# A change to a kernel

A Trainium2 kernel in raw Bass. Each change is traced through the code before it is run; then its result is given, and at the end why.

## The inputs

From the reference program:

~~~python
D_MODEL = 1024
BATCH = 1
SEQ = 512
DEPTH = 1
MIX_WIDTH = D_MODEL
CONV_WIDTH = D_MODEL // 2
CONV_GROUPS = 8
CONV_GROUP_DIM = CONV_WIDTH // CONV_GROUPS
CONV_KSIZE = 31
GMLP_WIDTH = MIX_WIDTH - CONV_WIDTH
GMLP_HEADS = 8
GMLP_HEAD_DIM = GMLP_WIDTH // GMLP_HEADS
CHUNK = 128
N_GROUPS = 4
EXPERTS_PER_GROUP = 8
N_EXPERTS = N_GROUPS * EXPERTS_PER_GROUP
TOP_K_INNER = 2
D_EXPERT = D_MODEL // 4
N_MOD = 6
EPS = 1e-6
kernel_name = "hybrid_conv_gmlp_hmoe_block"
_drawn_inputs = setup_inputs
def setup_inputs(seed: int = 0) -> dict:
    key = jax.random.key(seed)
    ks = jax.random.split(key, 24)
    f32 = jnp.float32
    L, D = DEPTH, D_MODEL
    n = lambda k, shape, s: jax.random.normal(k, shape, f32) * s
    return {
        "x": n(ks[0], (BATCH, SEQ, D), 1.0),
        "c": n(ks[1], (BATCH, D), 1.0),
        "w_ada": n(ks[2], (L, D, N_MOD * D), 0.5 * D ** -0.5),
        "b_ada": n(ks[3], (L, N_MOD * D), 0.01),
        "g_mix": 1.0 + n(ks[4], (L, D), 0.02),
        "w_in": n(ks[5], (L, D, 2 * MIX_WIDTH), D ** -0.5),
        "conv_w": n(ks[6], (L, CONV_KSIZE, CONV_WIDTH), CONV_KSIZE ** -0.5),
        "conv_b": n(ks[7], (L, CONV_WIDTH), 0.01),
        "conv_ln_g": 1.0 + n(ks[8], (L, CONV_GROUPS, CONV_GROUP_DIM), 0.02),
        "conv_ln_b": n(ks[9], (L, CONV_GROUPS, CONV_GROUP_DIM), 0.01),
        "sgu_ln_g": 1.0 + n(ks[10], (L, GMLP_HEADS, GMLP_HEAD_DIM), 0.02),
        "sgu_ln_b": n(ks[11], (L, GMLP_HEADS, GMLP_HEAD_DIM), 0.01),
        "sgu_w": n(ks[12], (L, GMLP_HEADS, CHUNK, CHUNK), CHUNK ** -0.5),
        "sgu_b": 1.0 + n(ks[13], (L, GMLP_HEADS, CHUNK), 0.1),
        "w_out": n(ks[14], (L, MIX_WIDTH, D), MIX_WIDTH ** -0.5),
        "g_ffn": 1.0 + n(ks[15], (L, D), 0.02),
        "w_coarse": n(ks[16], (L, D, N_GROUPS), D ** -0.5),
        "b_coarse": n(ks[17], (L, N_GROUPS), 0.01),
        "w_fine": n(ks[18], (L, N_GROUPS, D, EXPERTS_PER_GROUP), D ** -0.5),
        "b_fine": n(ks[19], (L, N_GROUPS, EXPERTS_PER_GROUP), 0.01),
        "w_gate": n(ks[20], (L, N_EXPERTS, D, D_EXPERT), D ** -0.5),
        "w_up": n(ks[21], (L, N_EXPERTS, D, D_EXPERT), D ** -0.5),
        "w_down": n(ks[22], (L, N_EXPERTS, D_EXPERT, D), D_EXPERT ** -0.5),
        "g_final": 1.0 + n(ks[23], (D,), 0.02),
    }
def setup_inputs(seed=0):
    import zlib
    import numpy as np
    out = dict(_drawn_inputs(seed))
    spreads = {}
    factors = {'b_ada': 4.465,
     'g_mix': 7.957,
     'conv_b': 8.0,
     'conv_ln_g': 8.0,
     'conv_ln_b': 64.0,
     'sgu_ln_g': 8.0,
     'sgu_ln_b': 8.0,
     'sgu_b': 3.194,
     'g_ffn': 5.961,
     'b_coarse': 8.0,
     'b_fine': 8.0,
     'g_final': 8.541}
    for name, (base, spread) in spreads.items():
        noise = np.random.default_rng([zlib.crc32(name.encode()), seed]).standard_normal(out[name].shape)
        drawn = base * np.exp(spread * noise) if base else spread * noise
        out[name] = __import__('jax').numpy.asarray(drawn.astype(out[name].dtype))
    for name, factor in factors.items():
        out[name] = (out[name] * factor).astype(out[name].dtype)
    return out
~~~

## The kernel

This version passes the check below. Parts that the changes do not touch are left out, as marked.

~~~python
from contextlib import ExitStack, contextmanager
import concourse.bass as bass
from concourse import mybir
P = 128
F32 = mybir.dt.float32
F16 = mybir.dt.float16
I32 = mybir.dt.int32
U32 = mybir.dt.uint32
ALU = mybir.AluOpType
ACT = mybir.ActivationFunctionType
AX_X = mybir.AxisListType.X
def build_block(nc, x, c, w_ada, b_ada, g_mix, w_in, conv_w, conv_b, conv_ln_g, conv_ln_b,
                sgu_ln_g, sgu_ln_b, sgu_w, sgu_b, w_out, g_ffn, w_coarse, b_coarse,
                w_fine, b_fine, w_gate, w_up, w_down, g_final, out):
    S, D = x.shape[1], x.shape[2]
    KC = D // P
    T = S // P
    CW = conv_w.shape[2]
    CT = CW // P
# ... lines 20 to 23 left out
    G = w_coarse.shape[2]
    EG = w_fine.shape[3]
    NE = G * EG
    DE = w_gate.shape[3]
    FC = DE // P
    NV = TAPS + 5 + 2
    HALF = D // 2
    SLOTS = 64
    NR = G + NE
    EPS = 1e-6
    RING = 6
    N_CONST = 6
    SLOT_W = 2 * KC * DE + FC * D
# ... lines 37 to 41 left out
    OOB = 2 * S * 2
    XG = 3
    assert (S, D, CW, HD, NE, DE, OOB) == (512, 1024, 512, 64, 32, 256, 2048)
    xn_rows = nc.dram_tensor("xn_rows", [S, D], F32).ap()
    y_rows = nc.dram_tensor("y_rows", [2 * 2 * S, HALF], F32).ap()
    with ExitStack() as ctx:
        def sb(name, shape, dt=F32):
            return ctx.enter_context(nc.sbuf_tensor(name, shape, dt))
        def sem(name):
            return ctx.enter_context(nc.semaphore(name))
        ps = ctx.enter_context(nc.psum_tensor("ps", [P, 8, HALF], F32))
        ring = sb("ring", [P, RING * SLOT_W])
        work = sb("work", [P, 12288])
        x_sb = sb("x_sb", [P, T, D])
        mod2 = sb("mod2", [P, HALF])
        ident = sb("ident", [P, P])
# ... lines 58 to 61 left out
        ones16 = sb("ones16", [P, P], F16)
# ... lines 63 to 74 left out
        tok_id = sb("tok_id", [P, T])
        stat = sb("stat", [P, 8, T])
        def ring_at(off, n):
            return ring[:, off:off + n]
# ... lines 79 to 81 left out
        bada_sb = ring_at(o, ROUNDS * HALF).rearrange("p (r n) -> p r n", r=ROUNDS)
        c_rep = ring_at(o + ROUNDS * HALF, KC * 32).rearrange("p (k m) -> p k m", k=KC)
        o = 2 * SLOT_W
        win_u = ring_at(o, KC * CW).rearrange("p (k n) -> p k n", k=KC)
        win_v = ring_at(o + 4096, KC * CW).rearrange("p (k n) -> p k n", k=KC)
        h_t = ring_at(o + 8192, KC * S).rearrange("p (k n) -> p k n", k=KC)
        o = 4 * SLOT_W
        win_a = ring_at(o, KC * CW).rearrange("p (k n) -> p k n", k=KC)
        win_g = ring_at(o + 4096, KC * CW).rearrange("p (k n) -> p k n", k=KC)
        y_pad = ring_at(o + 8192, CT * (S + PAD)).rearrange("p (i n) -> p i n", i=CT)
        v_sb = ring_at(o, T * CW).rearrange("p (t n) -> p t n", t=T)
        v_t = ring_at(o + 2048, CT * S).rearrange("p (i n) -> p i n", i=CT)
        w_sgu_t = ring_at(o + 4096, HEADS * P).rearrange("p (h n) -> p h n", h=HEADS)
        ln_sq = ring_at(o + 5120, S)
# ... lines 96 to 102 stand in the diff
        xn = work[:, 0:4096].rearrange("p (t n) -> p t n", t=T)
        sig = work[:, 4096:5120].rearrange("p (b n) -> p b n", b=2)
        w_sgu_raw = work[:, 5120:6144].rearrange("p (h n) -> p h n", h=HEADS)
        conv_raw = work[0:NV, 6144:6656]
        fine_raw = work[:, 6656:6912].rearrange("p (g k e) -> p g k e", g=G, k=KC)
        coarse_raw = work[:, 6912:6944].rearrange("p (k g) -> p k g", k=KC)
        tri = work[:, 6944:7072]
        mod01 = work[:, 0:2 * HALF].rearrange("p (r n) -> p r n", r=2)
        xg = work[:, 0:XG * D].rearrange("p (b k n) -> p b k n", b=XG, k=KC)
        xt = work[:, 3072:4096].rearrange("p (b k n) -> p b k n", b=2, k=KC)
# ... lines 113 to 116 left out
        picks = work[:, 5888:6400].bitcast(F16).rearrange("p (b t n) -> p b t n", b=2, t=T)
        o = [6400]
        def rt(n, dt=F32):
            a = work[:, o[0]:o[0] + n]
            o[0] += n
            return a if dt == F32 else a.bitcast(dt)
        coarse8 = rt(T * 8).rearrange("p (t n) -> p t n", t=T)
        top_c = rt(T * 8).rearrange("p (t n) -> p t n", t=T)
        top_ci = rt(T * 8, U32).rearrange("p (t n) -> p t n", t=T)
        c_exp = rt(T * 8).rearrange("p (t n) -> p t n", t=T)
        neg_max = rt(T)
        p_grp = rt(T)
        grp = rt(T)
        grp_hot = rt(T * G).rearrange("p (t g) -> p t g", t=T)
        fine_m = rt(T * NE).rearrange("p (t g e) -> p t g e", t=T, g=G)
        fine_s = rt(T * EG).rearrange("p (t e) -> p t e", t=T)
        top_f = rt(T * 8).rearrange("p (t n) -> p t n", t=T)
        top_fi = rt(T * 8, U32).rearrange("p (t n) -> p t n", t=T)
        gate_k = rt(2 * T).rearrange("p (k t) -> p k t", k=2)
        expert_k = rt(2 * T).rearrange("p (k t) -> p k t", k=2)
        e_diff = rt(T)
        hot0 = rt(T * NE).rearrange("p (t e) -> p t e", t=T)
# ... lines 139 to 145 stand in the diff
        block_info = rt(2 * NE, I32).rearrange("p (v e) -> p v e", v=2)
        row_idx_x = rt(2, U32)
        xg_x = rt(D).rearrange("p (k n) -> p k n", k=KC)
        xt_x = rt(KC * SLOTS).rearrange("p (k n) -> p k n", k=KC)
        gate_act_x, hid_x, hid_t_x = rt(P), rt(P), rt(P)
        y_exp_x = rt(HALF)
        picks_x = rt(T * P // 2, F16).rearrange("p (t n) -> p t n", t=T)
        assert o[0] <= 12288
        y_back = ring_at(0, T * 2 * D).rearrange("p (t k h n) -> p t k h n", t=T, k=2, h=2)
        acc = ring_at(T * 2 * D, 2 * D).rearrange("p (b n) -> p b n", b=2)
        gt2b = ring_at(T * 2 * D + 2 * D, D)
        gfin = ring_at(T * 2 * D + 3 * D, D)
        sq_junk = ring_at(T * 2 * D + 4 * D, D)
# ... lines 159 to 168 left out
        expert_in = [sem(f"expert_in{r}") for r in range(RING)]
        pool_consts = sem("pool_consts")
        pool_order = sem("pool_order")
# ... lines 172 to 174 left out
        dve_order = sem("dve_order")
# ... lines 176 to 211 left out
        conv_out = sem("conv_out")
        sgu_mixed = sem("sgu_mixed")
        sgu_out = sem("sgu_out")
        mix_done = sem("mix_done")
        x2_ready = sem("x2_ready")
# ... lines 217 to 223 stand in the diff
        h2_act = sem("h2_act")
        logits_done = sem("logits_done")
        logits_ready = sem("logits_ready")
        neg_max_ready = sem("neg_max_ready")
        c_exp_ready = sem("c_exp_ready")
        diff_ready = sem("diff_ready")
# ... lines 230 to 235 stand in the diff
        rows_ready = sem("rows_ready")
        gathered = [sem(f"gathered{b}") for b in range(XG)]
        xg_turned = sem("xg_turned")
        xt_ready = sem("xt_ready")
# ... lines 240 to 282 left out
        gate_dram = w_gate.rearrange("l e (p k) f -> (l e) p (k f)", k=KC)
        up_dram = w_up.rearrange("l e (p k) f -> (l e) p (k f)", k=KC)
# ... lines 285 to 301 stand in the diff
            blocks = eng.value_load(block_info[0:1, 0, bass.ds(e, 1)], min_val=0, max_val=S // SLOTS)
            with eng.If(blocks > 1):
                before = eng.value_load(block_info[0:1, 1, bass.ds(e, 1)], min_val=0, max_val=2 * S // SLOTS)
                with eng.Fori(1, blocks) as j:
                    yield before + j - 1
        @block.sync
        def _(sp):
            for t in range(T):
                sp.dma_start(x_sb[:, t, :], x_rows[t]).then_inc(x_in[t], 16)
            def ada_unit(n):
                b = n % ADA_BUFS
                if n >= ADA_BUFS:
                    sp.wait_ge(ada_used, n - ADA_BUFS + 1)
                r, k = n // KC, n % KC
                sp.dma_start(ada_buf(b), ada_v[:, k, r * ROUND:(r + 1) * ROUND]).then_inc(ada_in[b], 16)
            for n in range(KC):
                ada_unit(n)
            for q, dst, first in ((0, win_a, 0), (1, win_g, CW), (3, win_v, 3 * CW), (2, win_u, 2 * CW)):
                sp.dma_start(dst, win_dram[:, :, first:first + CW]).then_inc(win_in[q], 16)
            for n in range(KC, ROUNDS * KC):
                ada_unit(n)
            sp.wait_ge(z_done, 2 * CT)
            for h in range(HEADS):
                rows = slice(HD * (h % 2), HD * (h % 2) + HD)
                sp.dma_start(sgu_b_row[rows, h // 2, :], sgu_b[0, h:h + 1, :].to_broadcast([HD, P])
                             ).then_inc(sgu_rows_in, 16)
            sp.wait_ge(glu_ready, CT)
            sp.wait_ge(sgu_w_ready, 2)
            sp.wait_ge(router_packed, 1)
            sp.wait_ge(gt1_spread, 2)
            sp.wait_ge(mod_cols_in[0], 32)
            sp.dma_start(wout_sb, wout_dram).then_inc(wout_in, 16)
            sp.wait_ge(ada_used, ROUNDS * KC)
            sp.wait_ge(mod_rows_ready, ROUNDS)
            load_expert(sp, 0, 0, expert_in[0])
            load_expert(sp, 1, 1, expert_in[1])
            sp.wait_ge(z_done, 2 * CT + CT + T)
            load_expert(sp, 2, 2, expert_in[2])
            load_expert(sp, 3, 3, expert_in[3])
# ... lines 341 to 351 stand in the diff
                    sp.wait_ge(down_done, RING * i + r + 1)
                    load_expert(sp, e, r, expert_in[r])
            for e in range(NE - NE % RING, NE):
                sp.wait_ge(down_done, e - RING + 1)
                load_expert(sp, e, e % RING, expert_in[e % RING])
            sp.wait_ge(all_scattered, 1)
            back = y_rows.rearrange("(h k t p) n -> t k p h n", h=2, k=2, p=P)
            for t in range(T):
                for k in range(2):
                    sp.dma_start(y_back[:, t, k], back[t, k]).then_inc(y_in[t], 16)
            for t in range(T):
                sp.wait_ge(out_ready, t + 1)
                sp.dma_start(out_rows[t], x_sb[:, t, :]).then_inc(out_stored, 16)
            sp.wait_ge(out_stored, 16 * T)
        @block.gpsimd
        def _(pool):
            done = [0]
            def link(ins):
                ins.then_inc(pool_order, 1)
                done[0] += 1
                pool.wait_ge(pool_order, done[0])
            link(pool.memset(eps_col[:], EPS))
            link(pool.memset(ident[:], 1.0))
            pool.affine_select(out=ident[:], in_=ident[:], compare_op=ALU.is_equal, fill=0.0, base=0,
                               pattern=[[1, P]], channel_multiplier=-1).then_inc(norm_ready, 1)
            pool.memset(bada_sb, 0.0).then_inc(bada_zero, 1)
            pool.wait_ge(bada_zero, 1)
            bada_v = b_ada.rearrange("l (r q n) -> l r q n", q=4, n=HALF)
# ... lines 380 to 386 left out
            link(pool.affine_select(out=tri, in_=tri, compare_op=ALU.is_ge, fill=0.0, base=0,
                                    pattern=[[1, P]], channel_multiplier=-1))
            link(pool.memset(ones16[:], 1.0))
            link(pool.affine_select(out=before16[:], in_=ones16[:], compare_op=ALU.is_gt, fill=0.0, base=0,
                                    pattern=[[1, P]], channel_multiplier=-1))
            slot_i = slot_iota[:].bitcast(I32)
# ... lines 393 to 399 stand in the diff
            pool.memset(y_pad[:, :, 0:PAD], 0.0).then_inc(pool_consts, 1)
            pool.wait_ge(consts_in, 16 * N_CONST)
            link(pool.tensor_copy(w_router[:, :, 0:G], coarse_raw))
            for g in range(G):
                copied = pool.tensor_copy(w_router[:, :, G + g * EG:G + (g + 1) * EG], fine_raw[:, g])
# ... lines 405 to 410 stand in the diff
                    pool.wait_ge(xg_turned, e - XG + 1)
                pool.sem_inc(pool_go, 1)
                pool.indirect_dma_start(
                    xg[0:SLOTS, b3].rearrange("p k n -> p (k n)"), None, xn_rows,
                    bass.IndirectOffsetOnAxis(row_idx[0:SLOTS, b6, 0:1], 0),
                    bounds_check=S - 1, oob_is_err=False).then_inc(gathered[b3], 16)
            def scatter(e, b2, b6):
                pool.wait_ge(y_ready, e + 1)
                pool.sem_inc(pool_go, 1)
# ... lines 420 to 429 stand in the diff
                    pool.sem_inc(pool_go, 1)
                    pool.indirect_dma_start(
                        xg_x[0:SLOTS].rearrange("p k n -> p (k n)"), None, xn_rows,
                        bass.IndirectOffsetOnAxis(row_idx_x[0:SLOTS, 0:1], 0),
                        bounds_check=S - 1, oob_is_err=False).then_inc(ov_gathered, 16)
                    pool.wait_ge(ov_y, n + 1)
                    pool.sem_inc(pool_go, 1)
                    pool.indirect_dma_start(
                        y_rows, bass.IndirectOffsetOnAxis(row_idx_x[:, 1:2], 0), y_exp_x, None,
                        bounds_check=4 * S - 1, oob_is_err=False).then_inc(ov_scattered, 16)
# ... lines 440 to 457 left out
            for b in range(2):
                pool.wait_ge(scattered[b], 16 * NE // 2)
            pool.sem_inc(all_scattered, 1)
        @block.scalar
        def _(act):
            done = [0]
            def link(ins):
                ins.then_inc(act_order, 1)
                done[0] += 1
                act.wait_ge(act_order, done[0])
# ... lines 468 to 473 left out
            ):
                act.dma_start(conv_raw[row:row + src.shape[0]], src).then_inc(rows_in, 16)
# ... lines 476 to 487 left out
            for t in range(T):
                act.wait_ge(x_in[t], 16)
                link(act.activation(xn[:, t, :], x_sb[:, t, :], ACT.Square, accum_out=stat[:, 0, t:t + 1]))
                act.activation(stat[:, 1, t:t + 1], stat[:, 0, t:t + 1], ACT.Sqrt, bias=eps_col[:],
                               scale=1.0 / D).then_inc(x_root, 1)
# ... lines 493 to 511 left out
            def ln_square(n):
# ... lines 513 to 515 left out
                act.activation(ln_sq, ln_yc[:, n % 2, :], ACT.Square).then_inc(ln_squared, 1)
# ... lines 517 to 529 left out
            for n in range(2 * CT, 4 * CT):
# ... lines 531 to 541 left out
                if 9 <= n < 11:
                    act.wait_ge(gt1_spread, n - 8)
                    act.copy(gt1b[:, (n - 9) * HALF:(n - 8) * HALF], ps[:, 7, :]).then_inc(gt1_ready, 1)
# ... lines 545 to 550 left out
                if n + 1 < 8:
                    ln_square(n + 1)
            for i in range(CT):
# ... lines 554 to 577 stand in the diff
                               accum_out=p_grp[:, t:t + 1]).then_inc(c_exp_ready, 1)
            act.wait_ge(diff_ready, 1)
            act.activation(e_diff, e_diff, ACT.Exp).then_inc(diff_exp, 1)
            def turn_out(dst, bank, used, at, got):
                act.wait_ge(used, at)
                for k in range(KC):
                    last = act.activation(dst[:, k, :], ps[:, bank, k * SLOTS:(k + 1) * SLOTS], ACT.Identity,
                                          bias=mod_col[:, 0, k:k + 1], scale=a2_col[:, k:k + 1])
                last.then_inc(got, 1)
            def silu(dst, bank, used, at, got):
                act.wait_ge(used, at)
                act.activation(dst, ps[:, bank, 0:P], ACT.Silu).then_inc(got, 1)
            def y_out(dst, bank, used, at, got):
                act.wait_ge(used, at)
                act.copy(dst, ps[:, bank, :]).then_inc(got, 1)
            def expert_step(e, b2, first, last):
                if not last:
                    if not first:
                        act.wait_ge(gate_up_done, e)
                    turn_out(xt[:, 1 - b2], 1 - b2, xg_turned, e + 2, xt_ready)
# ... lines 598 to 600 left out
                if not first:
                    y_out(y_exp[:, 1 - b2, :], 6 - b2, down_done, e, y_ready)
                with extra_blocks(act, e) as n:
# ... lines 604 to 611 stand in the diff
            with act.Fori(0, 4) as i:
                for r in range(RING):
                    e = 3 + RING * i + r
                    act.wait_ge(scattered[r % 2], 16 * (3 * i + r // 2 + 1))
                    expert_step(e, (1 + r) % 2, False, False)
            for e in range(3 + 4 * RING, NE + 1):
                act.wait_ge(scattered[(e - 3) % 2], 16 * ((e - 3) // 2 + 1))
                if e < NE:
                    expert_step(e, e % 2, False, e == NE - 1)
                else:
                    y_out(y_exp[:, 1, :], 6, down_done, NE, y_ready)
            act.wait_ge(down_done, NE)
            act.dma_start(gfin, g_final.rearrange("(o d) -> o d", o=1).to_broadcast([P, D])
# ... lines 625 to 627 left out
            act.copy(gt2b[:, HALF:D], ps[:, 1, :]).then_inc(gt2_ready, 1)
            for t in range(T):
# ... lines 630 to 632 left out
                act.activation(acc[:, t % 2, :], y_back[:, t, 0].rearrange("p h n -> p (h n)"), ACT.Copy,
                               scale=gate_k[:, 0, t:t + 1]).then_inc(y0_scaled, 1)
                act.wait_ge(x3_ready, t + 1)
                link(act.activation(sq_junk, x_sb[:, t, :], ACT.Square, accum_out=stat[:, 4, t:t + 1]))
                act.activation(stat[:, 5, t:t + 1], stat[:, 4, t:t + 1], ACT.Sqrt, bias=eps_col[:],
                               scale=1.0 / D).then_inc(x3_root, 1)
        @block.vector
        def _(dve):
            done = [0]
            def link(ins):
                ins.then_inc(dve_order, 1)
                done[0] += 1
                dve.wait_ge(dve_order, done[0])
            dve.wait_ge(c_act_ready, 1)
            dve.tensor_copy(c_rep, c_col[:].unsqueeze(2).to_broadcast([P, KC, 32])).then_inc(c_rep_ready, 1)
# ... lines 648 to 655 left out
            def mod_rows(r, rows, bank):
                dve.wait_ge(ada_used, KC * (r + 1))
                dve.tensor_tensor(rows, ps[:, bank, :], bada_sb[:, r, :], ALU.add).then_inc(mod_rows_ready, 1)
# ... lines 659 to 669 left out
            dve.scalar_tensor_tensor(a1_col[:].rearrange("p (h j) -> p h j", h=2),
                                     mod1_nat[:, 1, :].rearrange("p (h j) -> p h j", h=2), 1.0,
                                     conv_c[:, :, TAPS + 5:TAPS + 7].rearrange("p j h -> p h j"),
                                     ALU.add, ALU.mult).then_inc(a1_ready, 1)
            dve.wait_ge(a1_ready, 1)
            dve.wait_ge(xnt_ready_dve, KC // 2)
            for k in range(0, KC, 2):
                dve.tensor_scalar(h_t[:, k, :], h_t[:, k, :], a1_col[:, k:k + 1], mod1_nat[:, 0, k:k + 1],
                                  ALU.mult, ALU.add).then_inc(h_dve, 1)
# ... lines 679 to 699 left out
            def ln_centre(n):
                src = v_t[:, n, :] if n < CT else y_cat[:, n - CT, :]
                dve.wait_ge(ln_mean, n + 1)
                dve.tensor_tensor(ln_yc[:, n % 2, :], src, ps[:, 5, :], ALU.subtract).then_inc(ln_centred, 1)
            def ln_norm(n):
                dst = v_t[:, n, :] if n < CT else y_cat[:, n - CT, :]
                dve.wait_ge(ln_rooted, n + 1)
                dve.reciprocal(ln_root, ln_root).then_inc(ln_rstd, 1)
                dve.wait_ge(ln_rstd, n + 1)
                dve.tensor_tensor(dst, ln_yc[:, n % 2, :], ln_root, ALU.mult).then_inc(ln_normed, 1)
            def sgu_weights(j):
                dve.wait_ge(sgu_w_turned, j + 1)
                dve.tensor_tensor(w_sgu_t[:, 4 * j:4 * j + 4, :],
                                  ps[:, 7, :].rearrange("p (h n) -> p h n", h=4),
                                  tri.unsqueeze(1).to_broadcast([P, 4, P]), ALU.mult).then_inc(sgu_w_ready, 1)
# ... lines 715 to 740 left out
            for i in range(CT):
                dve.wait_ge(sgu_mixed, 1)
                dve.wait_ge(sgu_rows_in, 16 * HEADS)
                bank = ps[:, i, :].rearrange("p (c n) -> p c n", c=T)
# ... lines 745 to 753 left out
            dve.scalar_tensor_tensor(a2_col[:], mod_col[:, 1, :], 1.0, gffn_col[:], ALU.add, ALU.mult
                                     ).then_inc(a2_ready, 1)
            dve.wait_ge(gt1_ready, 2)
            def residual(t):
                for h in range(2):
                    bank = 2 * (t % 2) + h
                    cols = slice(h * HALF, (h + 1) * HALF)
                    dve.wait_ge(mix_done, 2 * t + h + 1)
                    link(dve.tensor_tensor(ps[:, bank, :], ps[:, bank, :], gt1b[:, cols], ALU.mult))
                    dve.tensor_tensor(x_sb[:, t, cols], x_sb[:, t, cols], ps[:, bank, :], ALU.add
                                      ).then_inc(x2_ready, 1)
# ... lines 765 to 771 stand in the diff
                dve.wait_ge(a2_ready, 1)
                for k in range(KC // 2):
                    dve.tensor_scalar(y_cat[:, k, t * P:(t + 1) * P], ps[:, 4 + k // 4, (k % 4) * P:(k % 4 + 1) * P],
                                      a2_col[:, k:k + 1], mod_col[:, 0, k:k + 1], ALU.mult, ALU.add
                                      ).then_inc(h2_dve, 1)
            def logits_out(t):
                dve.wait_ge(logits_done, t + 1)
                dve.tensor_tensor(logits[:, t, :], ps[:, 6 + t % 2, 0:NR], b_router[:], ALU.add
# ... lines 780 to 789 stand in the diff
            for t in range(T):
                last = dve.max(top_c[:, t, :], coarse8[:, t, :])
            link(last)
            dve.tensor_scalar(neg_max, top_c[:, :, 0], -1.0, None, ALU.mult).then_inc(neg_max_ready, 1)
# ... lines 794 to 802 stand in the diff
            link(last)
            link(dve.reduce_sum(fine_s, fine_m.rearrange("p t g e -> p t e g"), AX_X))
# ... lines 805 to 807 left out
            dve.tensor_tensor(e_diff, top_f[:, :, 1], top_f[:, :, 0], ALU.subtract).then_inc(diff_ready, 1)
            for t in range(T):
# ... lines 810 to 856 stand in the diff
                                  ALU.is_equal).then_inc(got, 1)
            def rows(dst, used, at, got):
                dve.wait_ge(used, at)
                dve.tensor_scalar(dst, ps[:, 7, 0:2], row_off[:], None, ALU.add).then_inc(got, 1)
            def hidden(dst, act_in, bank, used, at, got):
                dve.wait_ge(used, at)
                dve.tensor_tensor(dst, act_in, ps[:, bank, P:2 * P], ALU.mult).then_inc(got, 1)
# ... lines 864 to 866 left out
            def step(e, b2, b6, first, pick_next, rows_next):
# ... lines 868 to 878 left out
                with extra_blocks(dve, e) as n:
                    past = place[:, :, bass.ds(e, 1)]
                    dve.tensor_scalar(past, past, -float(SLOTS), None, ALU.add).then_inc(ov_place, 1)
                    dve.wait_ge(ov_place, n + 1)
                    pick(e, picks_x, ov_picks)
                    dve.wait_ge(ov_free, n + 1)
# ... lines 885 to 897 stand in the diff
                for r in range(RING):
                    dve.wait_ge(scattered[r % 2], 16 * (3 * i + r // 2 + 1))
                    step(3 + RING * i + r, (3 + r) % 2, (3 + r + AHEAD) % RING, False, True, True)
            for e in range(3 + 4 * RING, NE):
                if e + AHEAD < NE:
                    dve.wait_ge(scattered[(e - 3) % 2], 16 * ((e - 3) // 2 + 1))
                step(e, e % 2, (e + AHEAD) % RING, False, e + AHEAD + 1 < NE, e + AHEAD < NE)
            dve.wait_ge(gt2_ready, 1)
            dve.wait_ge(gfin_in, 16)
            for t in range(T):
                a = acc[:, t % 2, :]
                dve.wait_ge(y0_scaled, t + 1)
                link(dve.scalar_tensor_tensor(a, y_back[:, t, 1].rearrange("p h n -> p (h n)"),
                                              gate_k[:, 1, t:t + 1], a, ALU.mult, ALU.add))
                link(dve.tensor_tensor(a, a, gt2b, ALU.mult))
                dve.tensor_tensor(x_sb[:, t, :], x_sb[:, t, :], a, ALU.add).then_inc(x3_ready, 1)
                dve.wait_ge(x3_root, t + 1)
                link(dve.reciprocal(stat[:, 6, t:t + 1], stat[:, 5, t:t + 1]))
                dve.scalar_tensor_tensor(x_sb[:, t, :], x_sb[:, t, :], stat[:, 6, t:t + 1], gfin,
                                         ALU.mult, ALU.mult).then_inc(out_ready, 1)
        @block.tensor
        def _(pe):
# ... lines 920 to 948 left out
            def z_tile(n):
                bank = n % 4
# ... lines 951 to 1031 left out
            for ch in range(T):
                for h in range(HEADS):
                    last = pe.matmul(ps[HD * (h % 2):HD * (h % 2) + HD, h // 2, ch * P:(ch + 1) * P],
                                     v_sb[:, ch, h * HD:(h + 1) * HD], w_sgu_t[:, h, :], start=True, stop=True,
                                     skip_group_check=True)
            last.then_inc(sgu_mixed, 1)
            ln_mean_of(2 * CT - 2)
# ... lines 1039 to 1064 stand in the diff
                pe.wait_ge(h2_dve, KC // 2 * (t + 1))
                for k in range(KC):
                    last = pe.matmul(ps[:, 6 + t % 2, 0:NR], y_cat[:, k, t * P:(t + 1) * P],
                                     w_router[:, k, :], start=(k == 0), stop=(k == KC - 1), skip_group_check=True)
                last.then_inc(logits_done, 1)
# ... lines 1070 to 1089 stand in the diff
                                     row_vals[:, t, bass.ds(e, 1), :].rearrange("p o v -> p (o v)"),
                                     start=(t == 0), stop=(t == T - 1), skip_group_check=True)
                last.then_inc(got, 1)
            def turn(src, bank, got):
                pe.sem_inc(tokens_here, 1)
                for k in range(KC):
                    last = pe.transpose(ps[:, bank, k * SLOTS:(k + 1) * SLOTS], src[0:SLOTS, k, :],
                                        ident[0:SLOTS, 0:SLOTS])
                last.then_inc(got, 1)
            def gate_up(src, bank, slot, got):
                w = ring[:, slot * SLOT_W:slot * SLOT_W + GU_W].rearrange("p (g k f) -> p g k f", g=2, k=KC)
                for k in range(KC):
                    for j in range(2):
                        last = pe.matmul(ps[SLOTS * j:SLOTS * (j + 1), bank, 0:2 * P].rearrange(
# ... lines 1104 to 1106 left out
            def turn_hidden(src, got):
                pe.transpose(ps[:, 4, 0:P], src, ident[:]).then_inc(got, 1)
            def down(src, bank, slot, got):
                w = ring[:, slot * SLOT_W + GU_W:(slot + 1) * SLOT_W].rearrange("p (c n) -> p c n", c=FC)
                for f in range(FC):
                    for j in range(2):
                        last = pe.matmul(ps[SLOTS * j:SLOTS * (j + 1), bank, :], src[:, f * SLOTS:(f + 1) * SLOTS],
                                         w[:, f, j * HALF:(j + 1) * HALF], start=(f == 0), stop=(f == FC - 1),
                                         skip_group_check=True)
                last.then_inc(got, 1)
            def step(e, b2, slot, b3, tokens, weights, first, y_free, find, nxt):
# ... lines 1118 to 1121 left out
                if nxt:
                    if not first:
                        pe.wait_ge(xt_ready, e)
                    pe.wait_ge(gathered[b3], tokens)
                    turn(xg[:, b3], 1 - b2, xg_turned)
                pe.wait_ge(xt_ready, e + 1)
                if not first:
                    pe.wait_ge(hid_ready, e)
                pe.wait_ge(expert_in[slot], weights)
# ... lines 1131 to 1138 left out
                with extra_blocks(pe, e) as n:
# ... lines 1140 to 1147 left out
                    turn(xg_x, b2, ov_turned)
                    pe.wait_ge(ov_xt, n + 1)
                    gate_up(xt_x, 3 - b2, slot, ov_gate_up)
                    pe.wait_ge(ov_hid, n + 1)
                    turn_hidden(hid_x, ov_hid_turned)
                    pe.wait_ge(ov_hid_t, n + 1)
# ... lines 1154 to 1160 stand in the diff
                    pe.wait_ge(rows_ready, e)
# ... lines 1162 to 1167 stand in the diff
                for r in range(RING):
                    s = (3 + r) % RING
                    step(3 + RING * i + r, (1 + r) % 2, s, (4 + r) % XG, 16 * (2 * i + (4 + r) // XG + 1),
                         48 * (i + (3 + r) // RING + 1), False, True, True, True)
            for e in range(3 + 4 * RING, NE):
                step(e, e % 2, e % RING, (e + 1) % XG, 16 * ((e + 1) // XG + 1), 48 * (e // RING + 1),
                     False, True, e + AHEAD < NE, e + 1 < NE)
            pe.wait_ge(y_ready, NE - 2)
            pe.wait_ge(hid_t_ready, NE)
            down(hid_t[:, (NE - 1) % 2], 6, (NE - 1) % RING, down_done)
# ... lines 1178 to 1200 left out
~~~

## The check

Each version is built for the chip and then run in the instruction-level simulator with its race detector on. The run must end, and the outputs must be finite and agree with the reference within bounds. A version can fail by a data race, a semaphore race, a deadlock, NaN or inf, wrong values, a read of memory that it has not written, or a refusal by the build. The simulator fills memory that was never written with NaN and refuses most reads of bytes that still belong to an earlier tile.

## Change 1, to the kernel above

~~~diff
--- before.py
+++ after.py
@@ -96,7 +96,7 @@
         sgu_b_row = ring_at(o + 6144, CT * P).rearrange("p (i n) -> p i n", i=CT)
         ln_yc = ring_at(o + 6656, 2 * S).rearrange("p (b n) -> p b n", b=2)
         ln_root = ring_at(o + 7680, S)
-        xn2 = ring_at(o + 10240, D).rearrange("p (k n) -> p k n", k=KC)
+        xn2 = ring_at(o + 8192, 2 * D).rearrange("p (b k n) -> p b k n", b=2, k=KC)
         gt1b = ring_at(o + 11264, D)
         wout_sb = work[:, 0:8192].rearrange("p (m n) -> p m n", m=KC)
         y_cat = work[:, 8192:12288].rearrange("p (m n) -> p m n", m=KC)
@@ -139,7 +139,6 @@
         hot1 = rt(T * NE).rearrange("p (t e) -> p t e", t=T)
         place = rt(T * NE).rearrange("p (t e) -> p t e", t=T)
         hot16 = rt(T * NE // 2, F16).rearrange("p (t e) -> p t e", t=T)
-        pre16 = rt((T + 1) * NE // 2, F16).rearrange("p (t e) -> p t e", t=T + 1)
         row_vals = rt(T * NE, F16).rearrange("p (t e v) -> p t e v", t=T, v=2)
         row_idx = rt(2 * RING, U32).rearrange("p (b v) -> p b v", v=2)
         blocks_f = rt(2 * NE).rearrange("p (v e) -> p v e", v=2)
@@ -217,7 +216,7 @@
         x2_squared = sem("x2_squared")
         x2_root = sem("x2_root")
         xn2_ready = sem("xn2_ready")
-        xn2_stored = sem("xn2_stored")
+        xn2_stored = [sem(f"xn2_stored{b}") for b in range(2)]
         xn2_turned = sem("xn2_turned")
         a2_ready = sem("a2_ready")
         h2_dve = sem("h2_dve")
@@ -230,6 +229,8 @@
         diff_exp = sem("diff_exp")
         hot_ready = sem("hot_ready")
         counted = sem("counted")
+        rows_from = sem("rows_from")
+        places_ready = sem("places_ready")
         routed = sem("routed")
         picks_ready = sem("picks_ready")
         rows_found = sem("rows_found")
@@ -285,17 +286,12 @@
         down_dram = w_down.rearrange("l e (c p) n -> (l e) p c n", p=P)
         def col_of(v):
             return v.rearrange("l (p k) -> (l p) k", k=KC)
-        def load_gate_up(eng, e, slot, done):
+        def load_expert(eng, e, slot, done):
             base = ring[:, slot * SLOT_W:(slot + 1) * SLOT_W]
             eng.dma_start(base[:, 0:GU_W // 2], gate_dram[e]).then_inc(done, 16)
             eng.dma_start(base[:, GU_W // 2:GU_W], up_dram[e]).then_inc(done, 16)
-        def load_down(eng, e, slot, done):
-            base = ring[:, slot * SLOT_W:(slot + 1) * SLOT_W]
             eng.dma_start(base[:, GU_W:SLOT_W].rearrange("p (c n) -> p c n", c=FC),
                           down_dram[e]).then_inc(done, 16)
-        def load_expert(eng, e, slot, done):
-            load_gate_up(eng, e, slot, done)
-            load_down(eng, e, slot, done)
         block = ctx.enter_context(nc.Block())
         @contextmanager
         def extra_blocks(eng, e):
@@ -341,11 +337,11 @@
             sp.wait_ge(conv_out, CT)
             sp.wait_ge(sgu_out, CT)
             load_expert(sp, 4, 4, expert_in[4])
-            load_gate_up(sp, 5, 5, expert_in[5])
             sp.wait_ge(xn2_turned, T)
-            sp.wait_ge(xn2_stored, 16 * T)
+            for b in range(2):
+                sp.wait_ge(xn2_stored[b], 16 * T // 2)
             sp.wait_ge(x2_ready, 2 * T)
-            load_down(sp, 5, 5, expert_in[5])
+            load_expert(sp, 5, 5, expert_in[5])
             with sp.Fori(0, (NE - RING) // RING) as i:
                 for r in range(RING):
                     e = RING + RING * i + r
@@ -393,7 +389,7 @@
             link(pool.iota(slot_i, pattern=[[0, 2], [1, SLOTS]], base=0, channel_multiplier=0))
             link(pool.tensor_copy(slot_iota[:], slot_i))
             tok_i = tok_id[:].bitcast(I32)
-            link(pool.iota(tok_i, pattern=[[P, T]], base=0, channel_multiplier=1))
+            link(pool.iota(tok_i, pattern=[[P, T]], base=-OOB, channel_multiplier=1))
             link(pool.tensor_copy(tok_id[:], tok_i))
             link(pool.memset(row_off[0:SLOTS, :], float(OOB)))
             link(pool.memset(row_off[SLOTS:P, :], float(OOB + 2 * S)))
@@ -405,6 +401,12 @@
                 if g < G - 1:
                     link(copied)
             copied.then_inc(router_packed, 1)
+            pool.wait_ge(mix_done, 2 * T)
+            pool.tensor_copy(row_vals[:, :, :, 0], tok_id[:].unsqueeze(2).to_broadcast([P, T, NE])
+                             ).then_inc(rows_from, 1)
+            link(pool.memset(xg, 0.0))
+            pool.wait_ge(logits_done, T)
+            link(pool.memset(xg_x, 0.0))
             def gather(e, b3, b6, wait_buffer):
                 pool.wait_ge(rows_ready, e + 1)
                 if wait_buffer:
@@ -420,10 +422,12 @@
                 pool.indirect_dma_start(
                     y_rows, bass.IndirectOffsetOnAxis(row_idx[:, b6, 1:2], 0), y_exp[:, b2], None,
                     bounds_check=4 * S - 1, oob_is_err=False).then_inc(scattered[b2], 16)
-            pool.wait_ge(xn2_stored, 16 * T)
+            for b in range(2):
+                pool.wait_ge(xn2_stored[b], 16 * T // 2)
             for e in range(AHEAD + 1):
                 gather(e, e % XG, e % RING, e >= XG)
             pool.sem_inc(ov_free, 1)
+            pool.wait_ge(routed, 1)
             def extra(e):
                 with extra_blocks(pool, e) as n:
                     pool.wait_ge(ov_rows, n + 1)
@@ -554,24 +558,29 @@
                 act.wait_ge(ln_normed, CT + i + 1)
                 act.activation(y_cat[:, i, :], y_cat[:, i, :], ACT.Silu, bias=conv_c[:, i, TAPS + 2:TAPS + 3],
                                scale=conv_c[:, i, TAPS + 1:TAPS + 2]).then_inc(conv_out, 1)
-            for t in range(T):
+            def norm2(t):
+                row = xn2[:, t % 2].rearrange("p k n -> p (k n)")
                 act.wait_ge(x2_ready, 2 * t + 2)
-                if t >= 1:
-                    act.wait_ge(xn2_stored, 16 * t)
-                    act.wait_ge(xn2_turned, t)
-                link(act.activation(xn2.rearrange("p k n -> p (k n)"), x_sb[:, t, :], ACT.Square,
-                                    accum_out=stat[:, 2, t:t + 1]))
+                if t >= 2:
+                    act.wait_ge(xn2_stored[t % 2], 16)
+                    act.wait_ge(xn2_turned, t - 1)
+                link(act.activation(row, x_sb[:, t, :], ACT.Square, accum_out=stat[:, 2, t:t + 1]))
                 act.activation(stat[:, 3, t:t + 1], stat[:, 2, t:t + 1], ACT.Sqrt, bias=eps_col[:],
                                scale=1.0 / D).then_inc(x2_root, 1)
                 act.wait_ge(xn2_ready, t + 1)
-                act.dma_start(xn_rows[t * P:(t + 1) * P, :], xn2.rearrange("p k n -> p (k n)")
-                              ).then_inc(xn2_stored, 16)
+                act.dma_start(xn_rows[t * P:(t + 1) * P, :], row).then_inc(xn2_stored[t % 2], 16)
+            def h2_out(t):
                 act.wait_ge(xn2_turned, t + 1)
                 act.wait_ge(a2_ready, 1)
                 for k in range(KC // 2, KC):
                     act.activation(y_cat[:, k, t * P:(t + 1) * P], ps[:, 4 + k // 4, (k % 4) * P:(k % 4 + 1) * P],
                                    ACT.Identity, bias=mod_col[:, 0, k:k + 1], scale=a2_col[:, k:k + 1]
                                    ).then_inc(h2_act, 1)
+            norm2(0)
+            for t in range(T):
+                if t + 1 < T:
+                    norm2(t + 1)
+                h2_out(t)
             act.wait_ge(neg_max_ready, 1)
             for t in range(T):
                 act.activation(c_exp[:, t, 0:G], logits[:, t, 0:G], ACT.Exp, bias=neg_max[:, t:t + 1],
@@ -604,8 +613,8 @@
                     turn_out(xt_x, b2, ov_turned, n + 1, ov_xt)
                     silu(gate_act_x, 3 - b2, ov_gate_up, n + 1, ov_silu)
                     y_out(y_exp_x, 5 + b2, ov_down, n + 1, ov_y)
+            turn_out(xt[:, 0], 0, xg_turned, 1, xt_ready)
             act.wait_ge(routed, 1)
-            turn_out(xt[:, 0], 0, xg_turned, 1, xt_ready)
             expert_step(0, 0, True, False)
             for e in (1, 2):
                 expert_step(e, e % 2, False, False)
@@ -765,7 +774,7 @@
                 dve.wait_ge(x2_root, t + 1)
                 dve.wait_ge(x2_ready, 2 * t + 2)
                 link(dve.reciprocal(stat[:, 7, t:t + 1], stat[:, 3, t:t + 1]))
-                dve.tensor_scalar(xn2, x_sb[:, t, :].rearrange("p (n k) -> p k n", k=KC),
+                dve.tensor_scalar(xn2[:, t % 2], x_sb[:, t, :].rearrange("p (n k) -> p k n", k=KC),
                                   stat[:, 7, t:t + 1], None, ALU.mult).then_inc(xn2_ready, 1)
             def router_in(t):
                 dve.wait_ge(xn2_turned, t + 1)
@@ -780,10 +789,12 @@
                                   ).then_inc(logits_ready, 1)
             residual(0)
             for t in range(T):
-                router_in(t)
                 if t + 1 < T:
                     residual(t + 1)
-                logits_out(t)
+                if t >= 1:
+                    logits_out(t - 1)
+                router_in(t)
+            logits_out(T - 1)
             dve.wait_ge(logits_ready, T)
             link(dve.memset(coarse8, -3.0e38))
             link(dve.tensor_copy(coarse8[:, :, 0:G], logits[:, :, 0:G]))
@@ -794,9 +805,8 @@
             for t in range(T):
                 last = dve.max_index(top_ci[:, t, :], top_c[:, t, :], coarse8[:, t, :])
             link(last)
-            link(dve.tensor_copy(grp, top_ci[:, :, 0]))
             small = slot_iota[:, 0:G].unsqueeze(1).to_broadcast([P, T, G])
-            link(dve.tensor_tensor(grp_hot, small, grp.unsqueeze(2).to_broadcast([P, T, G]), ALU.is_equal))
+            link(dve.tensor_tensor(grp_hot, small, top_ci[:, :, 0:1].to_broadcast([P, T, G]), ALU.is_equal))
             for t in range(T):
                 last = dve.tensor_tensor(fine_m[:, t], logits[:, t, G:NR].rearrange("p (g e) -> p g e", g=G),
                                          grp_hot[:, t, :].unsqueeze(2).to_broadcast([P, G, EG]), ALU.mult)
@@ -810,47 +820,25 @@
                 last = dve.max_index(top_fi[:, t, :], top_f[:, t, :], fine_s[:, t, :])
             link(last)
             for k in range(2):
-                link(dve.tensor_copy(expert_k[:, k, :], top_fi[:, :, k]))
-                link(dve.scalar_tensor_tensor(expert_k[:, k, :], grp, float(EG), expert_k[:, k, :],
-                                              ALU.mult, ALU.add))
+                last = dve.scalar_tensor_tensor(expert_k[:, k, :], top_ci[:, :, 0], float(EG), top_fi[:, :, k],
+                                                ALU.mult, ALU.add)
+            link(last)
             wide = slot_iota[:, 0:NE].unsqueeze(1).to_broadcast([P, T, NE])
             for k, hot in enumerate((hot0, hot1)):
-                link(dve.tensor_tensor(hot, wide, expert_k[:, k, :].unsqueeze(2).to_broadcast([P, T, NE]),
-                                       ALU.is_equal))
-            link(dve.tensor_tensor(hot0, hot0, hot1, ALU.add))
-            link(dve.tensor_copy(hot16, hot0))
-            link(dve.memset(pre16[:, 0, :], 0.0))
-            for t in range(T):
-                last = dve.tensor_tensor(pre16[:, t + 1, :], pre16[:, t, :], hot16[:, t, :], ALU.add)
-                if t < T - 1:
-                    link(last)
-            last.then_inc(hot_ready, 1)
-            link(dve.tensor_scalar(stat[:, 0, :], tok_id[:], -float(OOB), None, ALU.add))
-            tok_b = stat[:, 0, :].unsqueeze(2).to_broadcast([P, T, NE])
-            link(dve.tensor_copy(row_vals[:, :, :, 0], tok_b))
-            link(dve.tensor_scalar(hot1, hot1, float(S), None, ALU.mult))
-            link(dve.tensor_tensor(row_vals[:, :, :, 1], hot1, tok_b, ALU.add))
+                last = dve.tensor_tensor(hot, wide, expert_k[:, k, :].unsqueeze(2).to_broadcast([P, T, NE]),
+                                         ALU.is_equal)
+            link(last)
+            dve.tensor_tensor(hot16, hot0, hot1, ALU.add).then_inc(hot_ready, 1)
+            dve.wait_ge(rows_from, 1)
+            dve.scalar_tensor_tensor(row_vals[:, :, :, 1], hot1, float(S), row_vals[:, :, :, 0], ALU.mult, ALU.add
+                                     ).then_inc(dve_order, 1)
+            done[0] += 1
             dve.wait_ge(counted, 1)
-            link(dve.scalar_tensor_tensor(place, ps[:, 7, 0:T * NE].rearrange("p (t e) -> p t e", t=T), 1.0, hot0,
+            dve.wait_ge(hot_ready, 1)
+            link(dve.scalar_tensor_tensor(place, ps[:, 7, 0:T * NE].rearrange("p (t e) -> p t e", t=T), 1.0, hot16,
                                           ALU.add, ALU.mult))
             link(dve.tensor_scalar(place, place, -1.0, None, ALU.add))
-            info = block_info[:, 0, :]
-            link(dve.tensor_scalar(info, ps[:, 7, T * NE:T * NE + NE], float(SLOTS - 1), None, ALU.add))
-            link(dve.tensor_scalar(info, info, 6, None, ALU.logical_shift_right))
-            link(dve.tensor_scalar(blocks_f[:, 0, :], info, -1.0, 0.0, ALU.add, ALU.max))
-            link(dve.tensor_tensor_scan(blocks_f[:, 1, :], blocks_f[:, 0, :], blocks_f[:, 0, :], 0.0,
-                                        ALU.add, ALU.bypass))
-            link(dve.tensor_tensor(blocks_f[:, 1, :], blocks_f[:, 1, :], blocks_f[:, 0, :], ALU.subtract))
-            link(dve.memset(xg, 0.0))
-            link(dve.memset(xg_x, 0.0))
-            dve.tensor_copy(block_info[:, 1, :], blocks_f[:, 1, :]).then_inc(routed, 1)
-            dve.wait_ge(c_exp_ready, T)
-            dve.wait_ge(diff_exp, 1)
-            link(dve.reciprocal(p_grp, p_grp))
-            link(dve.tensor_scalar(grp, e_diff, 1.0, None, ALU.add))
-            link(dve.reciprocal(grp, grp))
-            link(dve.tensor_tensor(gate_k[:, 0, :], grp, p_grp, ALU.mult))
-            link(dve.tensor_tensor(gate_k[:, 1, :], gate_k[:, 0, :], e_diff, ALU.mult))
+            dve.tensor_copy(blocks_f[:, 1, :], ps[:, 7, T * NE:T * NE + NE]).then_inc(places_ready, 1)
             iota_b = slot_iota[:].unsqueeze(1).to_broadcast([P, T, P])
             def pick(e, dst, got):
                 dve.tensor_tensor(dst, iota_b, place[:, :, bass.ds(e, 1)].to_broadcast([P, T, P]),
@@ -885,13 +873,29 @@
                     rows(row_idx_x, ov_found, n + 1, ov_rows)
                     hidden(hid_x, gate_act_x, 3 - b2, ov_silu, n + 1, ov_hid)
                     hidden_t(hid_t_x, ov_hid_turned, n + 1, ov_hid_t)
-            dve.wait_ge(routed, 1)
             for e in range(AHEAD + 1):
                 if e >= 2:
                     dve.wait_ge(rows_found, e - 1)
                 pick(e, picks[:, e % 2], picks_ready)
                 if e >= 1:
                     rows(row_idx[:, e - 1, :], rows_found, e, rows_ready)
+            info = block_info[:, 0, :]
+            dve.wait_ge(places_ready, 1)
+            link(dve.tensor_scalar(info, blocks_f[:, 1, :], float(SLOTS - 1), None, ALU.add))
+            link(dve.tensor_scalar(info, info, 6, None, ALU.logical_shift_right))
+            link(dve.tensor_scalar(blocks_f[:, 0, :], info, -1.0, 0.0, ALU.add, ALU.max))
+            link(dve.tensor_tensor_scan(blocks_f[:, 1, :], blocks_f[:, 0, :], blocks_f[:, 0, :], 0.0,
+                                        ALU.add, ALU.bypass))
+            dve.tensor_tensor(block_info[:, 1, :], blocks_f[:, 1, :], blocks_f[:, 0, :], ALU.subtract
+                              ).then_inc(routed, 1)
+            dve.wait_ge(c_exp_ready, T)
+            dve.wait_ge(diff_exp, 1)
+            link(dve.reciprocal(p_grp, p_grp))
+            link(dve.tensor_scalar(grp, e_diff, 1.0, None, ALU.add))
+            link(dve.reciprocal(grp, grp))
+            link(dve.tensor_tensor(gate_k[:, 0, :], grp, p_grp, ALU.mult))
+            link(dve.tensor_tensor(gate_k[:, 1, :], gate_k[:, 0, :], e_diff, ALU.mult))
+            dve.wait_ge(routed, 1)
             for e in range(3):
                 step(e, e % 2, (e + AHEAD) % RING, e < 2, True, True)
             with dve.Fori(0, 4) as i:
@@ -1039,26 +1043,25 @@
             ln_var_of(2 * CT - 2)
             ln_mean_of(2 * CT - 1)
             ln_var_of(2 * CT - 1)
-            def mix(t):
-                for h in range(2):
-                    bank = 2 * (t % 2) + h
-                    if t >= 2:
-                        pe.wait_ge(x2_ready, 2 * (t - 2) + h + 1)
-                    for m in (*range(CT, 2 * CT), *range(CT)):
-                        if m == 0 and t == 0 and h == 0:
-                            pe.wait_ge(conv_out, CT)
-                        last = pe.matmul(ps[:, bank, :], y_cat[:, m, t * P:(t + 1) * P],
-                                         wout_sb[:, m, h * HALF:(h + 1) * HALF], start=(m == CT),
-                                         stop=(m == CT - 1))
-                    last.then_inc(mix_done, 1)
-            def route(t):
+            def mix(t, h):
+                bank = 2 * (t % 2) + h
+                if t >= 2:
+                    pe.wait_ge(x2_ready, 2 * (t - 2) + h + 1)
+                for m in (*range(CT, 2 * CT), *range(CT)):
+                    if m == 0 and t == 0 and h == 0:
+                        pe.wait_ge(conv_out, CT)
+                    last = pe.matmul(ps[:, bank, :], y_cat[:, m, t * P:(t + 1) * P],
+                                     wout_sb[:, m, h * HALF:(h + 1) * HALF], start=(m == CT), stop=(m == CT - 1))
+                last.then_inc(mix_done, 1)
+            def turn_xn2(t):
                 pe.wait_ge(xn2_ready, t + 1)
                 if t >= 1:
                     pe.wait_ge(h2_act, KC // 2 * t)
                     pe.wait_ge(h2_dve, KC // 2 * t)
                 for k in range(KC):
-                    last = pe.transpose(ps[:, 4 + k // 4, (k % 4) * P:(k % 4 + 1) * P], xn2[:, k, :], ident[:])
+                    last = pe.transpose(ps[:, 4 + k // 4, (k % 4) * P:(k % 4 + 1) * P], xn2[:, t % 2, k, :], ident[:])
                 last.then_inc(xn2_turned, 1)
+            def route(t):
                 if t >= 2:
                     pe.wait_ge(logits_ready, t - 1)
                 pe.wait_ge(h2_act, KC // 2 * (t + 1))
@@ -1070,20 +1073,30 @@
             pe.wait_ge(sgu_out, CT)
             pe.wait_ge(wout_in, 16)
             pe.wait_ge(router_packed, 1)
-            mix(0)
-            mix(1)
-            mix(2)
-            route(0)
-            mix(3)
-            for t in range(1, T):
+            for t in range(2):
+                for h in range(2):
+                    mix(t, h)
+            for t in range(2, T):
+                mix(t, 0)
+                turn_xn2(t - 2)
+                mix(t, 1)
+                route(t - 2)
+            for t in range(T - 2, T):
+                turn_xn2(t)
                 route(t)
             pe.wait_ge(hot_ready, 1)
+            def count(tiles, lhs, t):
+                n = tiles.stop - tiles.start
+                return pe.matmul(ps[:, 7, tiles.start * NE:tiles.stop * NE], lhs,
+                                 hot16[:, t, :].unsqueeze(1).to_broadcast([P, n, NE]), start=False,
+                                 stop=(t == T - 1), skip_group_check=True)
             pe.matmul(ps[:, 7, 0:T * NE], before16[:], hot16.rearrange("p t e -> p (t e)"), start=True, stop=False,
                       skip_group_check=True)
-            pe.matmul(ps[:, 7, 0:T * NE], ones16[:], pre16[:, 0:T].rearrange("p t e -> p (t e)"), start=False,
-                      stop=True, skip_group_check=True)
-            pe.matmul(ps[:, 7, T * NE:T * NE + NE], ones16[:], pre16[:, T], start=False, stop=True,
-                      skip_group_check=True).then_inc(counted, 1)
+            for t in range(T):
+                if t < T - 1:
+                    count(slice(t + 1, T), ones16[:], t)
+                last = count(slice(T, T + 1), ones16[:], t)
+            last.then_inc(counted, 1)
             def find_rows(e, src, got):
                 for t in range(T):
                     last = pe.matmul(ps[:, 7, 0:2], src[:, t, :],
@@ -1154,7 +1167,7 @@
                     down(hid_t_x, 5 + b2, slot, ov_down)
                     pe.wait_ge(ov_y, n + 1)
                     pe.sem_inc(ov_passed, 1)
-            pe.wait_ge(routed, 1)
+            pe.wait_ge(places_ready, 1)
             for e in range(AHEAD):
                 pe.wait_ge(picks_ready, e + 1)
                 if e:
@@ -1162,6 +1175,7 @@
                 find_rows(e, picks[:, e % 2], rows_found)
             pe.wait_ge(gathered[0], 16)
             turn(xg[:, 0], 0, xg_turned)
+            pe.wait_ge(routed, 1)
             for e in range(3):
                 step(e, e % 2, e, (e + 1) % XG, 16 * ((e + 1) // XG + 1), 48, e == 0, False, True, True)
             with pe.Fori(0, 4) as i:
~~~

### Trace

1. The diff, in order.
 - `xn2` becomes two buffers at ring `o + 8192`, 2048 columns. `pre16` goes, so every `rt` name after it moves down by 80 columns.
 - `xn2_stored` becomes two semaphores; `rows_from` and `places_ready` are new.
 - Slot 5 is loaded whole, after its waits.
 - `tok_id` starts at `-OOB`. Pool now writes `row_vals[..., 0]` and zeroes `xg` and `xg_x`. Pool's wait on `routed` follows the first gathers.
 - ACT: `norm2`/`h2_out` are interleaved, and the first `turn_out` precedes `routed`.
 - DVE: router order changes, casts are dropped, `places_ready` is split from `routed`, and block counts come after the picks.
 - PE: `mix(t, h)` and `turn_xn2` are interleaved; counting becomes eight matmuls in bank 7; waits move.

2. Does the new `xn2` hit live bytes? SLOT_W = 2*8*256 + 2*1024 = 6144. Slot 5 is o+6144..o+12288, with its up weights ending at o+10240. `xn2` covers o+8192..o+10240. `ln_root` ends at o+8192 and `gt1b` begins at o+11264. `y_pad` also starts at o+8192. The first writer is ACT's Square after `act.wait_ge(x2_ready, 2 * t + 2)`; that follows `mix_done`, which follows `pe.wait_ge(conv_out, CT)`, and conv outputs follow the convolution's reads. At the other end, `load_expert(sp, 5, 5, ...)` stands after `xn2_turned` 4, both stores at 32 and `x2_ready` 8. Both ends hold.

3. `xn2` reuse. t=0,1: fresh halves. t=2: `xn2_stored[0]` at 16 and `xn2_turned` at 1, meaning row 0 stored and turned. t=3: `xn2_stored[1]` at 16, turned 2. The second store on each semaphore is issued after that wait, so only one DMA can supply the first 16. DVE writes half t%2 after `x2_root` t+1, behind the same waits. Pool and SP wait for 32 on each. No mixed increments arise.

4. Can PE, ACT and DVE lock each other?
 - PE: mix 00, 01, 10, 11, 20, turn 0, mix 21, route 0, mix 30, turn 1, mix 31, route 1, turn 2, route 2, turn 3, route 3.
 - DVE: residual 0, residual 1, router_in 0, residual 2, logits 0, router_in 1, residual 3, logits 1, router_in 2, logits 2, router_in 3, logits 3.
 - ACT: norm 0, norm 1, h2 0, norm 2, h2 1, norm 3, h2 2, h2 3.
 - Residual 1 needs mix 11, which waits for nothing later. Turn 0 needs `xn2_ready` 1 and mix 20 needs `x2_ready` 1. Residual 2 needs mix 21 (`x2_ready` 2) and `x2_root` 3 from norm 2, which needs turned 1.
 - Logits 0 needs route 0, whose `h2_act` 4 and `h2_dve` 4 come from h2 0 and router_in 0. Residual 3 needs mix 31 at `x2_ready` 4 and turn 1 before it, which needs h2 counts of 4. Logits 1 needs `h2_act` 8: h2 1 follows norm 2, whose `xn2_ready` 3 was given in residual 2.
 - Route 2 needs `h2_act` 12, after norm 3 and `xn2_ready` 4 from residual 3. Route 3 needs `logits_ready` 2. Every chain ends.

5. Banks there. Mix uses 0..3, guarded by `x2_ready, 2 * (t - 2) + h + 1`; turn uses 4 and 5, guarded by both h2 counts at 4t; route uses 6 and 7, guarded by `logits_ready, t - 1`. `y_cat` columns of tile t are rewritten only after turn t, hence after that tile's mix. Ordered.

6. Pool writes into `work`. Summing `rt` from 6400: `hot1` ends 7056, `place` 7184, `hot16` 7248, `row_vals` 7376, `row_idx` 7388, `blocks_f` 7452, `block_info` 7516, `xg_x` 7518..8542. `row_vals` and `xg` (0..3072) lie in `wout_sb`, free at `mix_done` 8, which Pool waits for. `xg_x` reaches into `y_cat` by 350 columns. Is that early? `pool.wait_ge(logits_done, T)` stands before its memset, and the last `y_cat` read is route 3. Both memsets are linked before any gather.

7. Values. `tok_id` holds -2048..-1537, exact in fp16. Row value 1 is hot1*512 plus that, within -2048..-1025, also exact. DVE waits `rows_from` before reading column 0. The row-value instruction increments `dve_order` without a wait, but `done` is raised, so the linked `place` wait needs the full total; `places_ready` comes later and PE reads `row_vals` only after it.

8. Dropped casts. `top_ci` and `top_fi` are uint32 tensor inputs beside fp32; VectorE computes in fp32 and converts integer operands, so indices up to 31 are exact. `grp` is later written as e_diff+1 before its reciprocal. `hot16` is the sum formerly held in `hot0`; DVE waits `hot_ready` before using it in `place`.

9. Counting. `before16` with `start=True` covers columns 0:128 and clears the bank's bits. t=0 adds to 32:128, t=1 to 64:128, t=2 to 96:128, the same prefixes as `pre16`. Columns 128:160 have clear bits: t=0 overwrites and t=1..3 add, giving the total. `stop` on only the last matters little: the Trainium skill's PSUM page says `last_mm` behaves as plain accumulation, and the group check is skipped. Bank 7's last logits were read before `hot_ready`. The output is [128, n*32] while the moving operand is [128, n, 32] with a zero step; element counts 96, 64 and 32 agree. Whether the builder demands equal ranks is not shown, so a small doubt stays.

10. Bank 7 after counting. DVE copies totals to `blocks_f[:, 1, :]` and raises `places_ready`; PE's `find_rows` with `start=True` waits for it, so neither totals nor `place` input can be overwritten.

11. Moved `routed`. DVE: pick 0; pick 1, rows 0; later picks wait `rows_found`, which PE gives after `places_ready` alone. PE then waits `gathered[0]`, needing rows 0, stores and Pool's memsets, none behind `routed`. Pool's last prefetch gather may need a row from a step; that step needs `routed`, which DVE raises without Pool's gathers. ACT's `turn_out` needs `xg_turned` 1, and its exponentials precede it, so DVE's `diff_exp` wait is met. Each engine's first `value_load` of `block_info` follows its own `routed` wait. The scan and subtraction are linked, and `info` reads `blocks_f` after `wait_ge(places_ready, 1)`.

12. No fault is established. The riskiest new access is Pool's memset of `xg_x` over `y_cat`, closed by `pool.wait_ge(logits_done, T)`; the remaining doubt is the builder's view of the broadcast count operand. The forecast is that the version passes.

Verdict before the run: it passes the check (chance of passing: 82 in 100).

### Result

The version passed the check.

## Why change 1 passed

A near version failed with a data race:

~~~text
RaceCondition: Single-core race (core 0)
WRITE(work) without proper synchronization with prior op READ(work) which is PE instruction #427, but this WRITE is only synchronized with PE instructions through #426.
Prior Instruction I-4476 :  PE Matmult wait:S[h2_dve]>=8 out=[dt.float32@ps_set+3584:[[4096, 128], [1, 36]]] in=[dt.float32@w_router_set:[[288, 128], [1, 36]], dt.float32@work_set+8320:[[12288, 128], [1, 128]]] start_tensor_calc=True stop_tensor_calc=False tile_size=(128, 128) tile_position=(0, 0) 
Current Instruction I-306 :  PL Memset wait:S[pool_order]>=21 out=[dt.float32@work_set+7518:[[12288, 128], [1, 1024]]] mode=Const constant=0  update:S[pool_order]++1
~~~

From that version to this one:

~~~diff
--- before.py
+++ after.py
@@ -406,4 +406,5 @@
                              ).then_inc(rows_from, 1)
             link(pool.memset(xg, 0.0))
+            pool.wait_ge(logits_done, T)
             link(pool.memset(xg_x, 0.0))
             def gather(e, b3, b6, wait_buffer):
@@ -1085,8 +1086,8 @@
                 route(t)
             pe.wait_ge(hot_ready, 1)
-            def count(tiles, lhs, t, start):
+            def count(tiles, lhs, t):
                 n = tiles.stop - tiles.start
                 return pe.matmul(ps[:, 7, tiles.start * NE:tiles.stop * NE], lhs,
-                                 hot16[:, t, :].unsqueeze(1).to_broadcast([P, n, NE]), start=start,
+                                 hot16[:, t, :].unsqueeze(1).to_broadcast([P, n, NE]), start=False,
                                  stop=(t == T - 1), skip_group_check=True)
             pe.matmul(ps[:, 7, 0:T * NE], before16[:], hot16.rearrange("p t e -> p (t e)"), start=True, stop=False,
@@ -1094,6 +1095,6 @@
             for t in range(T):
                 if t < T - 1:
-                    count(slice(t + 1, T), ones16[:], t, False)
-                last = count(slice(T, T + 1), ones16[:], t, t == 0)
+                    count(slice(t + 1, T), ones16[:], t)
+                last = count(slice(T, T + 1), ones16[:], t)
             last.then_inc(counted, 1)
             def find_rows(e, src, got):
~~~

The easiest place to break is Pool's `link(pool.memset(xg_x, 0.0))`. By the printed `rt` sizes, `xg_x` covers columns 7518 to 8541 of `work`, and `y_cat` starts at 8192, so 350 columns are shared. The router matmuls read `y_cat` there.

Pool's earlier `pool.wait_ge(mix_done, 2 * T)` covers PE only through the last mix matmul. On PE, `route(1)`, both remaining `turn_xn2` calls, `route(2)` and `route(3)` come after the last mix.

The near version lacked `pool.wait_ge(logits_done, T)`. Its message names exactly this pair: memset I-306 writes 1024 columns from `work_set+7518`, while matmul I-4476, waiting `h2_dve>=8`, reads 128 columns from `work_set+8320`. That address is 8192 + 128, which is `y_cat[:, 0, 128:256]` in `route(1)`. The memset was ordered with PE only through #426, likely the last mix matmul; the read is #427.

In this version `logits_done` reaches 4 only after `route(3)`'s last matmul. By the TensorE page, matmuls complete in program order, so every router read is over before the memset. The deciding rule comes from the message: a write must be synchronized with the prior read of the same bytes, and a wait on an earlier PE instruction does not cover a later one.

On a chip. No chip run of this version is shown, and a pass in the simulator leaves that open.

The trace in hindsight. The forecast was right, and step 6 decided it: it found the 350 shared columns and the line that orders them. Step 11 has two false phrases. "The scan and subtraction are linked": only the scan is; the subtraction ends in `.then_inc(routed, 1)` and is covered by `dve.wait_ge(routed, 1)`. "which PE gives after `places_ready` alone": PE also waits `pe.wait_ge(picks_ready, e + 1)`. Neither changes the result. The pass settles step 9's doubt about operand ranks for the builder. Step 2 rested on left-out convolution lines for the last `y_pad` reads, and step 11 on the left-out value of `AHEAD`.

To carry over. When a memset of an aliased buffer moves to another engine, work out its column range and wait for the last reader of every buffer it overlaps; here `mix_done` freed `wout_sb` but not `y_cat`.
